# A change to a kernel

A Trainium2 kernel in raw Bass. Each change is traced through the code before it is run; then its result is given, and at the end why.

## The inputs

From the reference program:

~~~python
D_MODEL = 1024
BATCH = 1
SEQ = 256
DEPTH = 2
MIX_WIDTH = D_MODEL
SSD_HEADS = 8
SSD_HEAD_DIM = 64
SSD_INNER = SSD_HEADS * SSD_HEAD_DIM
SSD_GROUPS = 2
SSD_STATE = 128
SSD_CONV = 4
SSD_CHUNK = 256
SSD_XBC = SSD_INNER + 2 * SSD_GROUPS * SSD_STATE
SC_HEADS = 4
SC_HEAD_DIM = 64
SC_WIDTH = SC_HEADS * SC_HEAD_DIM
SC_CONV = 3
NSA_HEADS = 4
NSA_HEAD_DIM = 64
NSA_WIDTH = NSA_HEADS * NSA_HEAD_DIM
NSA_KV = NSA_HEAD_DIM
CMP_BLOCK = 32
CMP_STRIDE = 16
CMP_HIDDEN = 128
SEL_BLOCK = 64
SEL_TOPK = 16
SEL_LOCAL = 2
WINDOW = 512
Q_BLOCK = 128
ROPE_THETA = 10000.0
D_FF = 2752
FFN_CONV = 3
EPS = 1e-6
NEG = -1e30
FORCE = 1e9
IN_SIZES = (SSD_INNER, SSD_XBC, SSD_HEADS, SC_WIDTH, SC_WIDTH, SC_WIDTH, NSA_WIDTH,
            NSA_KV, NSA_KV, NSA_KV, NSA_KV, NSA_KV, NSA_KV, 3 * NSA_HEADS)
N_IN = sum(IN_SIZES)
GRID_W = 64
CTX_LEN = 256
N_MIXERS = 4
N_MOD = 9
D_FF_2 = 2816
ROPE_BASE = 10000.0
ROPE_DIM = 64
NEG_INF = -1e30
MLA_HEADS = 8
MLA_Q_RANK = 512
MLA_NOPE = 128
def setup_inputs(seed=0):
    out = dict(first_inputs(seed))
    for name, value in second_inputs(seed + 1).items():
        if name != "x":
            out[name + "_2"] = value
    return out
def setup_inputs(seed=0):
    import zlib
    import numpy as np
    out = dict(_drawn_inputs(seed))
    spreads = {}
    factors = {'ssd_d': 5.875,
     'ssd_norm_w': 3.509,
     'cmp_k_pos': 8.0,
     'cmp_v_pos': 8.0,
     'ffn_norm_w': 3.17,
     'ffn_conv_b': 3.16,
     'final_norm_w': 2.776,
     'mod_b_2': 2.872,
     'norm_g_2': 8.0,
     'final_norm_g_2': 2.802,
     'mla_q_norm_2': 8.0,
     'mla_kv_norm_2': 8.0,
     'swa_sink_2': 8.0}
    for name, (base, spread) in spreads.items():
        noise = np.random.default_rng([zlib.crc32(name.encode()), seed]).standard_normal(out[name].shape)
        drawn = base * np.exp(spread * noise) if base else spread * noise
        out[name] = jnp.asarray(drawn.astype(out[name].dtype))
    for name, factor in factors.items():
        out[name] = (out[name] * factor).astype(out[name].dtype)
    return out
~~~

## The kernel

This version passes the check below. Parts that the changes do not touch are left out, as marked.

~~~python
from contextlib import ExitStack
import concourse.bass as bass
import numpy as np
from concourse import mybir
F32 = mybir.dt.float32
F32R = mybir.dt.float32r
ALU = mybir.AluOpType
ACT = mybir.ActivationFunctionType
AXX = mybir.AxisListType.X
P = 128
DM = 1024
KD = DM // P
T = 256
EPS = 1e-6
NEG = -1e30
LAYERS = 2
# ... lines 17 to 21 left out
FF1_UP = [f"l{_l}_up" for _l in range(LAYERS)]
CMP_BLOCK, CMP_STRIDE, N_CMP = 32, 16, 15
TM = HEADS + 64 + 64 + 12
U_KCVC, U_VCKC, U_KS, U_KW, U_Q, U_SCB, U_SCC, U_SCH, U_XBC, U_Z, U_TILES = 0, 1, 2, 3, 4, 6, 8, 10, 12, 20, 24
PAD = 3
UW = PAD + T
# ... lines 28 to 37 left out
MOD_PANELS = LAYERS * N_MOD * DM // MODW
MOD_FIRST, MOD_COUNT = {"mod": 0}, {"mod": MOD_PANELS}
CHUNKS = LAYERS * N_MOD * KD
STAGES = []
for _l in range(LAYERS):
# ... lines 43 to 59 left out
THIN_DOWN = [f"l{_l}_down" for _l in range(LAYERS)]
# ... lines 61 to 90 left out
for _l in range(LAYERS):
    WHOLE_AFTER[f"l{_l}_in", IN_ORDER[6]] = [(f"l{_l}_cmp", n) for n in range(2)]
STREAM = ([(name, count, width, True) for name, count, width in STAGES] + [("mod", MOD_PANELS, KD * MODW, False)]
          + [(f"l{l}_cmp", 2, PANEL, False) for l in range(LAYERS)] + [(f"mla_pair{p}", 2, PAIR_W, False) for p in range(4)])
# ... lines 95 to 107 left out
for _k, (_name, _n, _) in enumerate(ORDER):
# ... lines 109 to 112 left out
NORMS = (([whole_norm(KD), whole_norm(4), whole_norm(KD)] * LAYERS)[1:] + [whole_norm(KD, T, 2 * T), whole_norm(KD, 0, 2 * T)]
         + [BY_STREAM, whole_norm(2, 0, 2 * T), whole_norm(4, 0, 2 * T)] + [BY_STREAM] * 3 + [whole_norm(KD)] * 2)
def table(widths):
    out, at = {}, 0
# ... lines 117 to 120 left out
PARAMS, PARAM_W = table(
    [(f"{n}{l}", w) for l in range(LAYERS) for n, w in (
# ... lines 123 to 125 left out
    + [("final1", KD), ("cond", KD * 2), ("mod_norm", LAYERS * 3 * KD), ("mod_b", LAYERS * N_MOD * KD),
       ("final2", KD), ("q_norm", 4), ("kv_norm", 2), ("sink", SWA_HEADS)])
CONSTS, CONST_W = table([("ident", P), ("tri", 2 * T), ("rot", P), ("cos1", T), ("sin1", T), ("cos2", T), ("sin2", T),
# ... lines 129 to 132 left out
        self.at = {}
    def take(self, name, n):
        base = self.at.get(name, 0)
        self.at[name] = base + n
        return base
class Chain:
    def __init__(self, eng, sem):
        self.eng, self.sem, self.n = eng, sem, 0
    def __call__(self, ins):
        self.n += 1
        ins.then_inc(self.sem, 1)
        self.eng.wait_ge(self.sem, self.n)
# ... lines 145 to 160 left out
    at = KD * P if (name, n) == raws_of(name, 1)[-1] and name.endswith("_in") else 0
# ... lines 162 to 166 left out
ENTERED = {at: i + 1 for i, at in enumerate(ENTERED)}
# ... lines 168 to 173 left out
def two_blocks(nc, xT, ctxT, params_d, consts_d, weights, out_d):
    ctx = ExitStack()
    with ctx:
# ... lines 177 to 185 left out
        def S(name):
            if name not in sems:
                sems[name] = ctx.enter_context(nc.semaphore(name))
            return sems[name]
# ... lines 190 to 195 left out
        h_wide = [sb(f"h_{n}", [P, KD, 2 * T], F32R, at=H + 16384 * i) for i, n in enumerate(("hi", "lo"))]
        h_thin = [sb(f"hx_{n}", [P, KD, T], F32R, at=H + 8192 * i) for i, n in enumerate(("hi", "lo"))]
        raw_in = [sb(f"raw_{n}", [P, KD - 1, RAW_W], F32R, at=H + 16384 + 7232 * i) for i, n in enumerate(("hi", "lo"))]
# ... lines 199 to 215 left out
        modT = sb("modT", [P, LAYERS * N_MOD * KD, 2])
# ... lines 217 to 234 left out
        decays = [sb(f"decays{i}", [P, 2, 384], at=H + at) for i, at in enumerate((16384, 29696))]
# ... lines 236 to 243 left out
        raw_end = [sb(f"raw_end_{n}", [P, RAW_W], F32R, at=A + 6144 + 2048 * i) for i, n in enumerate(("hi", "lo"))]
        cond_diag = sb("cond_diag", [P, 2, 512], at=A + 4096)
        cva = sb("cva", [P, 2, 2, T], at=H)
        raw_last = [sb(f"raw_last_{n}", [P, T], F32R, at=H + 4096 + 1024 * i) for i, n in enumerate(("hi", "lo"))]
# ... lines 248 to 260 left out
        bank = [ctx.enter_context(nc.psum_tensor(f"bank{b}", [P, 512], F32)) for b in range(8)]
# ... lines 262 to 264 left out
        def con(name, a=0, b=None):
            at, w = CONSTS[name]
            return consts[:, at + a:at + (w if b is None else b)]
# ... lines 268 to 271 left out
        ident = con("ident")
        U, at = region(0, U_TILES, UW)
        xc, at = region(at, 8, T)
        xdt, at = region(at, 2, INNER)
        yss = U[:, 0:4, PAD:UW]
        nsa_y = U[:, 4:6, PAD:UW]
        krq, at = region(at, 4, T)
        tm, at = region(at, 2, TM)
        acsT, at = region(at, T)
        nPCT, at = region(at, 2, P)
        lat_hi = sb("lat_hi", [P, 6, 512], F32R, at=M)
        lat_lo = [sb(f"lat_lo{i}", [P, 3, 512], F32R, at=H + 16384 * i + 10240) for i in range(2)]
        key_rope, at = region(6 * 512, 512)
# ... lines 285 to 295 left out
        sq_q, at = region(KD * 2 * T, 8, T)
        sq_qrot, at = region(at, 8, T)
        sq_k, at = region(at, SWA_KV, 512)
        sq_v, at = region(at, 4, T)
# ... lines 300 to 305 left out
        def lat_unit(u):
            p, b = u // 4, u % 4
            return p, b, slice(b * P, (b + 1) * P), 512 if b < 2 else T
        def h_of(N):
            return h_wide if N > T else h_thin
        def raw_of(k, shifted=False):
            if k == KD - 1:
                return raw_end if shifted else raw_last
            return [x[:, k, :] for x in raw_in]
        def hidden(half, N):
            return half[:, :].rearrange("p (n t) -> p n t", t=N)
        def mod(l, c, k, s):
            q = (l * N_MOD + c) * KD + k
            return modT[:, q, s:s + 1]
        def ctx_scaled(k):
            return sil[:, k % 2, k // 2 % 2 * T:k // 2 % 2 * T + T]
        def part_bank(m, s):
            return bank[6] if (m, s) == (KD - 2, 1) else bank[4] if s else bank[4 + m % 2]
        mla_out_bank = bank[2][:, :]
        swa_out_bank = bank[0][:, 0:T]
        def out_bank(m):
            return bank[(0, 2, 3, 4, 5, 6, 0, 2)[m]]
        def token_sum(b):
            return bank[7][:, 4 * b:4 * b + 4]
        rstd_spread = bank[7][:, T:2 * T]
        def head_sum(b):
            return bank[1][:, 4 * b:4 * b + 4]
        head_rstd = bank[1][:, T:2 * T]
        def in_bank(j):
            return bank[(j + 1) % 2 if j < 9 else 0]
        halves = (slice(0, 64), slice(64, P))
        def compressed(u):
            return bank[1][:, 0:2 * N_CMP] if u else bank[2][:, T:T + 2 * N_CMP]
        def nsa_unit(u):
            i, b = u // 2, u % 2
# ... lines 341 to 346 stand in the diff
        @block.sync
        def _(sp):
            for q in (0, 2, 3):
                sp.dma_start(res[:, 2 * q:2 * q + 2, 0:T], xT[:, 2 * q:2 * q + 2, :]).then_inc(S(f"x_in{q}"), 16)
            sp.sem_inc(S("raw_free"), RAW)
            for k, (name, n, width) in enumerate(ORDER):
                if (name, n) == ("l0_in", IN_ORDER[3]):
                    sp.dma_start(params[:, KD:PARAM_W], params_d[:, KD:PARAM_W]).then_inc(S("params_in"), 16)
                if (name, n) == ("l0_in", IN_ORDER[4]):
                    sp.dma_start(consts[:, P:CONST_W], consts_d[:, P:CONST_W]).then_inc(S("consts_in"), 16)
                if (name, n) == ("l0_out", 0):
                    sp.dma_start(res[:, :, T:2 * T], ctxT).then_inc(S("ctx_in"), 16)
                sp.wait_ge(S("raw_free"), k + 1)
                slot = raw_slot(name, n)
                src = weights[name][n]
                if name == "mod":
                    src = weights[name][n * P:(n + 1) * P].rearrange("q p k -> q (p k)")
                begin = FRONT_HALVES[0][1] if k == 0 else 0
                if begin:
                    sp.dma_start(raw[slot][:, 0:begin], src[:, 0:begin]).then_inc(S("front_landed"), 16)
                sp.dma_start(raw[slot][:, begin:width], src[:, begin:width]).then_inc(S(f"landed{slot}"), 16)
            for i in range(KD // 2):
                sp.wait_ge(S("final_out"), 2 * i + 2)
                sp.dma_start(out_d[:, 2 * i:2 * i + 2, :], normed_f[:, 2 * i:2 * i + 2, 0:T]).then_inc(S("stored"), 16)
            sp.wait_ge(S("stored"), 16 * (KD // 2))
        @block.gpsimd
        def _(pool):
            for n in inv:
                nc.gpsimd.memset(inv[n][:, :], 1.0 / n).then_inc(S("fills"), 1)
            nc.gpsimd.memset(eps[:, :], EPS).then_inc(S("fills"), 1)
            nc.gpsimd.memset(eps_squared[:, :], EPS * EPS).then_inc(S("fills"), 1)
            def short_products(l):
                pool.wait_ge(S("in_scaled"), 8 * l + 7)
                pool.wait_ge(S("in_evac"), 10 * l + 10)
                for t in range(2):
                    cc = U[:, U_SCC + t, PAD:UW]
                    nc.gpsimd.tensor_tensor(cc, cc, U[:, U_SCH + t, PAD:UW], ALU.mult).then_inc(S("short_prod"), 1)
# ... lines 384 to 389 left out
            for i, (squares, adds, a, b) in enumerate(NORMS):
# ... lines 391 to 398 left out
                if i % 3 == 0 and i // 3 < LAYERS:
# ... lines 400 to 402 left out
        def _(pe):
            tally = Tally()
            take = tally.take
            def mm(out, lhsT, rhs, start, stop):
                return nc.tensor.matmul(out, lhsT, rhs, start=start, stop=stop, skip_group_check=True)
# ... lines 408 to 435 left out
            def cols(w, a, n=P):
                return both(w, slice(None), slice(a, a + n))
# ... lines 438 to 488 left out
            def norm_by_stream():
# ... lines 490 to 492 left out
                def one(s):
                    at = slice(s * T, (s + 1) * T)
# ... lines 495 to 523 left out
            def first_panels(name, order, ready, sums, sums_at=4):
                ws = {}
                for s in order:
                    at = slice(s * T, (s + 1) * T)
                    for n in range(2):
                        for k in range(KD):
# ... lines 530 to 533 left out
                            for half in range(2):
                                last = mm3(bank[2 * n + half][:, at], cols(ws[n], (half * KD + k) * P),
                                           both(h_wide, slice(None), k, at), k == 0, k == KD - 1)
# ... lines 537 to 540 left out
            def project_by_stream(name, ready):
# ... lines 542 to 544 left out
                for n in range(KD // 2):
                    w = panel(name, n)
                    for s, at in ((0, slice(0, T)), (1, slice(T, 2 * T))) if n == KD // 2 - 1 else ((0, slice(0, 2 * T)),):
                        for t in range(2):
# ... lines 549 to 554 left out
                            for k in range(0 if m else MLA_OUT_BEGUN, KD):
                                if m == 0:
                                    ready(k)
                                last = mm3(o[:, at], cols(w, (t * KD + k) * P), both(h, slice(None), k, at),
# ... lines 559 to 566 left out
            def down_by_stream(name, mid_base):
# ... lines 568 to 570 left out
                def tile(m, w, k, at, s=0):
                    return mm3(part_bank(m, s)[:, at], cols(w, k * P), both(f, slice(None), k, at), k == 0, k == HALF_FF - 1)
                ws = []
                for m in range(KD):
# ... lines 575 to 577 left out
                    for k in range(HALF_FF):
                        if m == 0 and k in (0, HALF_FF - 1):
                            pe.wait_ge(S("ff_mid"), mid_base + HALF_FF - (0 if k else 1))
                        last = tile(m, ws[m], k, slice(0, 2 * T if m < KD - 2 else T))
                    last.then_inc(S("panels_used" if m < KD - 2 else "part_done"), 1)
                for m in (KD - 2, KD - 1):
                    if m == KD - 1:
                        pe.wait_ge(S("res_done"), b + KD - 1)
                    for k in range(HALF_FF):
                        last = tile(m, ws[m], k, slice(T, 2 * T), 1)
# ... lines 588 to 591 left out
            def project(name, N, ready):
                b = take("res_done", KD)
                h = h_of(N)
                for n in range(KD // 2):
                    w = panel(name, n)
                    for t in range(2):
# ... lines 598 to 600 left out
                        for k in range(0 if m else SWA_OUT_BEGUN, KD):
                            if m == 0:
                                ready(k)
                            last = mm3(bank[4 + t][:, 0:N] if m else swa_out_bank, cols(w, (t * KD + k) * P),
                                       both(h, slice(None), k), k == 0, k == KD - 1)
                        last.then_inc(S("panels_used" if t else "half_panel"), 1)
            def down(name, N, mid_base):
# ... lines 608 to 611 left out
                for n in [panel_at(name, step) for step in range(KD * per)]:
# ... lines 613 to 616 left out
                    for k in range(HALF_FF):
# ... lines 618 to 622 left out
                        else:
                            last = mm3(bank[4 + m % 2][:, 0:N], cols(w, k * P), both(f, slice(None), at), *edges)
                    last.then_inc(S("panels_used"), 1)
            def up(name, count, N, sem, ready=None, first=0):
                b = take(sem, count)
                h = h_of(N)
                for n in range(first, count):
                    w = panel(name, n)
                    if n >= 2:
                        pe.wait_ge(S(sem), b + n - 1)
                    for half in range(2):
                        o = bank[2 * (n % 2) + half][:, 0:N]
                        for k in range(KD):
                            if ready and n == half == 0:
                                ready(k)
                            last = mm3(o, cols(w, (half * KD + k) * P), both(h, slice(None), k), k == 0, k == KD - 1)
# ... lines 639 to 694 left out
            def mixers(l):
# ... lines 696 to 698 left out
                e = take("in_evac", 10)
# ... lines 700 to 703 left out
                for k in range(KD):
# ... lines 705 to 709 left out
                    for tb in range(2):
                        o, x = bank[2 + tb][:, 0:T], both(h, slice(None), k, slice(tb * P, (tb + 1) * P))
# ... lines 712 to 741 left out
                    if l == 0:
                        pe.wait_ge(S("cond_diag"), 4 * i + 4)
                        if i == 0:
                            pe.wait_ge(S("rstd_kept"), 1)
                        else:
                            pe.wait_ge(S("cond_act"), i)
                        mm(bank[7][:, :], inv[1024][:, :], cond_diag[:, i % 2, :], True, True).then_inc(S("cond_spread"), 1)
                held = {}
                def taken(i):
                    if 3 <= i < 10 or i == 11:
                        pe.wait_ge(S("in_scaled"), q + (i - 2 if i < 10 else 8))
                    else:
                        pe.wait_ge(S("in_evac"), e + min(i, 9) + 1)
                def in_steps(a, b):
                    for i in range(a, b):
                        j, t, k = i // 16, i // 8 % 2, i % 8
                        if t == k == 0:
                            held[0] = panel(L + "_in", IN_ORDER[j])
                            if j >= 3:
                                taken(j - 1 if j > 9 else j - 2)
                        last = mm3(in_bank(j)[:, t * T:(t + 1) * T], cols(held[0], (t * KD + k) * P),
                                   both(h, slice(None), k), k == 0, k == KD - 1)
                        if t and k == KD - 1:
                            last.then_inc(S("panels_used"), 1)
                in_steps(32, 34)
                if l == 0:
                    pe.wait_ge(S("ident_in"), 16)
                spread_rstd(l)
                in_steps(34, 42)
                spread_condition(0)
                in_steps(42, 50)
# ... lines 773 to 782 stand in the diff
                a = dtw[:, 7, :].rearrange("p (b h) -> p b h", b=2)
                d = take("dt_ready", 1)
                pe.wait_ge(S("dt_ready"), d + 1)
                tri = con("tri").rearrange("p (b t) -> p b t", b=2)
                mm(bank[5][:, 0:HEADS], tri[:, 0, 0:P], a[:, 0, :], True, True)
                mm(bank[5][:, 8:16], tri[:, 0, P:T], a[:, 0, :], True, False)
                mm(bank[5][:, 8:16], tri[:, 1, P:T], a[:, 1, :], False, True)
                for at in (0, 32):
                    mm(bank[5][at:at + HEADS, T:2 * T], a[:, 0, :], tri[:, 0, :], True, False)
                for at in (0, 32):
                    last = mm(bank[5][at:at + HEADS, T:2 * T], a[:, 1, :], tri[:, 1, :], False, True)
                last.then_inc(S("cumulated"), 1)
                in_steps(72, 80)
                spread_condition(3)
                in_steps(80, 96)
                tk = take("tpos_ready", 1)
                pe.wait_ge(S("tpos_ready"), tk + 1)
                pe.wait_ge(S("raw_free"), RAW_AT[L + "_cmp", 0] + RAW)
                ws = [whole(L + "_cmp", c) for c in range(2)]
                for i in range(CMP_BLOCK // 2):
                    for c in range(2):
                        rows, at = 64 * c + 32 * (i % 2), (16 * c + i) * N_CMP
                        last = mm(bank[6][rows:rows + 32, 0:P], tpos[:, at:at + 32], ws[c][:, i * P:(i + 1) * P], i < 2, i >= 14)
                        if i == 15:
                            last.then_inc(S("raw_free"), 1)
                x, d, n0 = 8 * l, 4 * l, 4 * l
                def scores(u):
                    i, _, qs, W = nsa_unit(u)
                    if u == 0:
                        pe.wait_ge(S("kv_ready"), l + 1)
                    else:
# ... lines 814 to 816 left out
                    for r in range(2):
                        for h2, rows in enumerate(halves):
                            mm(bank[2 + h2][:, r * W:(r + 1) * W], krq[rows, 2 + i, qs], krq[rows, r ^ h2, 0:W], True, True)
                    mm(compressed(u), krq[:, 2 + i, qs], kc[:, :, :].rearrange("p h n -> p (h n)"), True,
# ... lines 821 to 845 left out
                def spread(t):
# ... lines 847 to 852 left out
                    for h2, at in enumerate((0, 32)):
# ... lines 854 to 856 left out
                def head_pair(t):
# ... lines 858 to 861 left out
                    for kb, to, at in ((0, slice(0, T), slice(0, T)), (1, slice(P, T), slice(T, 384))):
                        for h2, rows in enumerate(halves):
                            hh = 2 * t + h2
                            last = mm(o[rows, to], xdt[:, kb, hh * 64:(hh + 1) * 64], p[:, h2, at], kb == 0, kb == 1)
# ... lines 866 to 883 left out
                def product(u):
# ... lines 885 to 887 left out
                    for h2, rows in enumerate(halves):
                        mm(o[rows, 0:P], vc[:, :], nPCT[0:N_CMP, h2, :], True, False)
                    for c in range(2 * b + 2):
                        branch, kb = divmod(c, b + 1)
                        for h2, rows in enumerate(halves):
                            last = mm(o[rows, 0:P], tm[:, kb, 8 + 64 * branch:72 + 64 * branch],
# ... lines 894 to 898 left out
                def out_part(n, ks):
                    for t in range(2):
                        for k in ks:
# ... lines 902 to 906 left out
                            last = mm3(out_bank(2 * n + t)[:, 0:T], cols(ws[n], (t * KD + k) * P), both(h, slice(None), k),
# ... lines 908 to 968 left out
            for l in range(LAYERS):
                mixers(l)
                ffn1_raw(l)
                if l == LAYERS - 1:
# ... lines 973 to 978 left out
            for i, n in ((2, 1), (3, 3)):
                w = panel("mla_down", n)
                pe.wait_ge(S("lat_evac"), i - 1)
                for t in range(2 if n < 3 else 1):
                    for k in range(KD):
                        last = mm3(bank[2 * (i % 2) + t][:, :], cols(w, (t * KD + k) * P), both(h, slice(None), k),
# ... lines 985 to 990 left out
            for b4 in range(4):
                blk = slice(b4 * P, (b4 + 1) * P)
# ... lines 993 to 996 left out
            mm(bank[4][:, 0:T], con("rot"), key_rope[:, 0:T], True, True).then_inc(S("rotated"), 1)
# ... lines 998 to 1014 left out
            def pair_keys(p):
# ... lines 1016 to 1022 left out
                for t in range(2, 4):
                    tile_free(p, t)
                    for tb in range(2):
                        b4 = 2 * (t - 2) + tb
                        o, blk = pair_bank(p, t)[:, tb * T:(tb + 1) * T], slice(b4 * P, (b4 + 1) * P)
# ... lines 1028 to 1041 left out
            def pair_rot(p):
                _, qr, _, _, _ = pairs[p % 2]
                pe.wait_ge(S("pair_evac"), 7 * p + 7)
                mm(rot_bank(p)[:, 0:T], con("rot"), qr[:, 0:T], True, True).then_inc(S("pair_rot"), 1)
            def lat_scores(u):
# ... lines 1047 to 1054 left out
                if b < 2:
                    for h2, rows in enumerate(halves):
                        mm(bank[h2][:, 0:T], qrot[rows, q], key_rope[rows, 0:T], False, False)
                for h2, rows in enumerate(halves):
                    last = mm(bank[h2][:, W - T:W], qr[rows, q], key_rope[rows, T:2 * T], False, True)
# ... lines 1060 to 1083 left out
            def mla_out_begin(a, b):
                w = panel("mla_o", 0)
                for k in range(a, b):
                    mla_out_ready(k)
                    mm3(mla_out_bank, cols(w, k * P), both(h, slice(None), k), k == 0, False)
# ... lines 1089 to 1110 left out
            def rotate(g):
                if g >= 2:
                    pe.wait_ge(S("swa_rope"), g - 1)
                for t in range(2):
                    turn = mm(bank[4 + g % 2][:, t * T:(t + 1) * T], con("rot"),
                              sq_q[:, 2 * g + t, :] if g < 4 else sq_k[:, 2 * t, 0:T], True, True)
                turn.then_inc(S("swa_rot"), 1)
            def swa_scores(u):
# ... lines 1119 to 1126 left out
                for a, x in ((0, sq_qrot), (T, sq_q)):
                    for h2, rows in enumerate(heads):
                        last = mm(bank[2 * (u % 2) + h2][:, a:a + T], x[rows, i, q],
                                  sq_k[rows, i // 4 * 2 + (i // 2 % 2 ^ h2), a:a + T], True, True)
                last.then_inc(S("swa_scored"), 1)
            for n in range(7):
# ... lines 1133 to 1135 left out
                if n == 0:
                    for k in range(KD):
# ... lines 1138 to 1140 left out
                        for t in range(2):
                            last = mm3(bank[0][:, t * T:(t + 1) * T], cols(w, (t * KD + k) * P),
                                       both(h, slice(None), k, slice(0, T)), k == t == 0, k == KD - 1)
                        if k == 4:
                            sums(1)
                for t in range(2) if n else ():
                    if n < 4:
                        for k in range(KD):
                            if n == 1 and t == 0 and k == KD // 2:
                                panel("swa_qkv", n)
                            last = mm3(bank[n % 2][:, t * T:(t + 1) * T], cols(w, (t * KD + k) * P),
                                       both(h, slice(None), k, slice(0, T)), k == 0, k == KD - 1)
                    elif n < 6:
                        if t:
                            continue
                        for k in range(KD):
                            if n == 4:
                                ready(1, k)
                            last = mm3(bank[2 * (n % 2)][:, :], cols(w, k * P), both(h, slice(None), k),
                                       k == 0, k == KD - 1)
                    else:
                        for tb in range(2):
# ... lines 1163 to 1168 left out
                            for k in range(KD):
# ... lines 1170 to 1172 left out
                                last = mm3(bank[6 + t][:, tb * T:(tb + 1) * T],
                                           both(h, slice(None), k, slice(c * P, (c + 1) * P)), cols(w, k * T, T),
# ... lines 1175 to 1188 left out
            def swa_products(u):
# ... lines 1190 to 1195 left out
                for c in range(4):
                    for h2, rows in enumerate(heads):
                        last = mm(bank[6 + u % 2][rows, 0:P], sq_v[:, c, i // 2 * 64:(i // 2 + 1) * 64],
# ... lines 1199 to 1202 left out
            def swa_out_begin(a, b):
                w = panel("swa_o", 0)
                for k in range(a, b):
                    swa_out_ready(k)
                    mm3(swa_out_bank, cols(w, k * P), both(h_thin, slice(None), k), k == 0, False)
# ... lines 1208 to 1221 left out
            norm_by_token(LAYERS, 0)
        @block.scalar
        def _(act):
# ... lines 1225 to 1277 left out
            def second_high(i):
                part, half = divmod(i, 2)
                s = half_slot("l1_in", 1)
                if part == 0:
# ... lines 1282 to 1284 left out
                    at = slice(half * KD // 2 * P, (half + 1) * KD // 2 * P)
                    run(w_hi[s][:, at], raw[raw_slot("l1_in", 1)][:, at], ACT.Copy)
                else:
                    if half == 0:
                        act.wait_ge(S(f"landed{raw_slot('l1_in', 2)}"), landed_value("l1_in", 2))
                    ks = slice(half * KD // 2, (half + 1) * KD // 2)
# ... lines 1291 to 1333 left out
            def enter(after, tools, shift, first=True, x_done=None, c_half=None):
                _, part, root = tools
                b = take("norm_scaled", 2 * KD)
                def tile(n):
                    s, k = divmod(n, KD)
                    at = slice(s * T, (s + 1) * T)
# ... lines 1340 to 1374 left out
            def first_input():
                slot, s = raw_slot("l0_in", 0), half_slot("l0_in", 0)
                for i in range(4):
# ... lines 1378 to 1382 left out
                    at = slice(*FRONT[i])
# ... lines 1384 to 1418 left out
            def ffn1(l, after):
# ... lines 1420 to 1425 left out
                if l == LAYERS - 1:
# ... lines 1427 to 1440 left out
                def tile(n, ahead):
# ... lines 1442 to 1455 left out
                    if l == LAYERS - 1 and 12 <= n < 12 + KD:
# ... lines 1457 to 1462 left out
                if l < LAYERS - 1:
# ... lines 1464 to 1533 left out
            def mixers(l):
                L = f"l{l}"
                if l == 0:
                    first_input()
                    high("l0_in", 1)
                    take("norm_sum", 1)
                sums = take("norm_sum", 0)
                q = take("in_scaled", 8)
                e = take("in_evac", 10)
                x = take("xbc_conv", 8)
                def evacuate(j):
                    n = IN_ORDER[j]
                    src = in_bank(j)[:, :].rearrange("p (a t) -> p a t", a=2)
                    u = U[:, 2 * n - 2:2 * n, PAD:UW]
                    if 3 <= j < 9:
                        act.wait_ge(S("in_scaled"), q + j - 2)
                    else:
                        panel_done(L + "_in", n)
                    if j == 0:
                        act.wait_ge(S("rstd_ready"), l + 1)
                        for tb in range(2):
                            last = run(tm[:, tb, :], bank[2 + tb][:, 0:TM], ACT.Identity, scale=rstd[:, tb:tb + 1])
                    elif j == 1:
                        last = run(U[:, U_KCVC:U_KS + 1:2, PAD:UW], src, ACT.Copy)
                    elif j in (7, 8):
                        last = run(u, u, ACT.Silu)
                    elif j in (2, 10):
                        last = run(u, src, ACT.Copy)
                    else:
                        for t in range(2):
                            p = 2 * (j - 3) + t
# ... lines 1565 to 1570 stand in the diff
                    act.wait_ge(S("xbc_conv"), x + t + 1)
                    run(xc[:, t, :], xc[:, t, :], ACT.Silu).then_inc(S("xbc_ready"), 1)
                def conditions(first, end):
                    for i in range(first, end if l == 0 else first):
                        if i >= 8 and i % 4 == 0:
                            act.wait_ge(S("cond_spread"), i // 4 - 1)
                        run(cond_diag[:, i // 4 % 2, i % 4 * P:(i % 4 + 1) * P], ident, ACT.Copy,
                            scale=par("cond", i, i + 1)).then_inc(S("cond_diag"), 1)
                def condition(i):
                    if l == 0:
                        rows = cond[:, :, :].rearrange("p s (q k) -> p s q k", k=KD)
                        act.wait_ge(S("cond_spread"), i + 1)
                        for j in range(4):
                            k, s = divmod(4 * i + j, 2)
                            last = run(rows[:, s, :, k], bank[7][:, j * P:(j + 1) * P], ACT.Silu, scale=float(DM))
                        last.then_inc(S("cond_act"), 1)
                ahead(0)
                root_by_token(sums)
                evacuate(0)
                if l == 0:
                    act.wait_ge(S("params_in"), 16)
                    act.wait_ge(S("ident_in"), 16)
                conditions(0, 8)
                act.wait_ge(S("dt_raw"), l + 1)
                run(dtw[:, 1, :], dtw[:, 0, :], ACT.Exp, scale=-1.0).then_inc(S("dt_exp"), 1)
                run(gate[:, :, :], tm[:, :, 136:148], ACT.Exp, scale=-1.0).then_inc(S("dt_exp"), 1)
                run(ea[:, :], par(f"a_log{l}"), ACT.Exp).then_inc(S("dt_exp"), 1)
                evacuate(1)
                ahead(1)
                condition(0)
                conditions(8, 12)
# ... lines 1602 to 1663 left out
                def out(u):
                    i, _, qs, _ = nsa_unit(u)
                    act.wait_ge(S("nsa_prod"), n0 + u + 1)
                    run(nsa_y[:, i, qs], bank[6 + u % 2][:, 0:P], ACT.Copy).then_inc(S("nsa_out"), 1)
# ... lines 1668 to 1711 left out
                for at, i in enumerate((1, 0)):
# ... lines 1713 to 1729 left out
            for l in range(LAYERS):
                mixers(l)
                ffn1(l, f"l{l + 1}_in" if l + 1 < LAYERS else "m0a_up0")
# ... lines 1733 to 1882 left out
        def _(dve):
# ... lines 1884 to 1895 left out
            def front_low(name, i):
# ... lines 1897 to 1902 left out
                s, at = half_slot(name, 0), slice(*FRONT_HALVES[i])
# ... lines 1904 to 2001 left out
            def enter(after, gate_of, gain, shift, landed, first=True, x_done=None, c_half=None):
# ... lines 2003 to 2005 left out
                def add(k, s):
                    at = slice(s * T, (s + 1) * T)
# ... lines 2008 to 2013 left out
                def scaled(n):
                    s, k = divmod(n, KD)
                    at = slice(s * T, (s + 1) * T)
                    V.scalar_tensor_tensor(normed_f[:, k, at], res[:, k, at], gain(k, s), rstd[:, at], ALU.mult,
                                           ALU.mult).then_inc(S("norm_scaled"), 1)
                def split_low(n):
                    s, k = divmod(n, KD)
                    at = slice(s * T, (s + 1) * T)
# ... lines 2022 to 2059 left out
            def normed(K, N, src, dst, gain, sem):
                rms(K, N)
                for k in range(K):
                    V.scalar_tensor_tensor(dst(k), src(k), gain(k), rstd[:, 0:N], ALU.mult,
                                           ALU.mult).then_inc(S(sem), 1)
# ... lines 2065 to 2102 left out
            def ffn1(l, after):
# ... lines 2104 to 2174 left out
                if l < LAYERS - 1:
# ... lines 2176 to 2178 left out
            def down_to_streams(name, after):
# ... lines 2180 to 2183 left out
                def split_low(n):
                    k, at = n % KD, slice(T, 2 * T) if n < KD else slice(0, T)
# ... lines 2186 to 2317 left out
            def rope(out, x, rot, cos, sin, n, sem, work):
# ... lines 2319 to 2321 left out
                link(V.tensor_tensor(r, rot, s, ALU.mult))
                x2 = work[:, 1, 0:n * T].rearrange("p (a t) -> p a t", a=n)
                link(V.tensor_tensor(x2, x, c, ALU.mult))
                V.tensor_tensor(out, r, x2, ALU.add).then_inc(S(sem), 1)
                dve.wait_ge(S(sem), take(sem, 1) + 1)
            def mixers(l):
# ... lines 2328 to 2330 left out
                else:
                    second_input(KD - 1)
                low(f"l{l}_in", 1)
                e, scaled = take("in_evac", 10), take("in_scaled", 8)
                roots = take("rms_done", 1)
                dve.wait_ge(S("rms_done"), roots + 1)
                V.reciprocal(rstd[:, 0:2], rstd[:, 0:2]).then_inc(S("rstd_ready"), 1)
                dve.wait_ge(S("norm_split"), split_done)
                V.memset(tpos[:, CMP_BLOCK * N_CMP:], 0.0)
                link(V.memset(U[:, U_SCC:U_Z, 0:PAD], 0.0))
                ex, x, z, z2, p, dt = (dtw[:, i, :] for i in (1, 2, 3, 4, 5, 6))
                def dt_biased():
                    dve.wait_ge(S("in_evac"), e + 1)
                    b2 = par(f"dt_bias{l}").unsqueeze(1).to_broadcast([P, 2, HEADS])
                    link(V.tensor_tensor(x.rearrange("p (b h) -> p b h", b=2), tm[:, :, 0:HEADS], b2, ALU.add))
                    V.scalar_tensor_tensor(dtw[:, 0, :], x, -1.0, x, ALU.mult, ALU.max).then_inc(S("dt_raw"), 1)
                def dt_soft():
                    dve.wait_ge(S("dt_exp"), 3 * l + 3)
                    link(V.tensor_scalar(z, ex, 2.0, None, ALU.add))
                    link(V.reciprocal(z, z))
                    link(V.tensor_tensor(z, z, ex, ALU.mult))
                    link(V.tensor_tensor(z2, z, z, ALU.mult))
                    link(V.tensor_scalar(p, z2, 1.0 / 17, None, ALU.mult))
                    for c in (15, 13, 11, 9, 7, 5, 3):
                        link(V.scalar_tensor_tensor(p, p, 1.0 / c, z2, ALU.add, ALU.mult))
                    link(V.scalar_tensor_tensor(p, p, 1.0, z, ALU.add, ALU.mult))
                    link(V.tensor_scalar(x, x, 0.0, None, ALU.max))
                    link(V.scalar_tensor_tensor(dt, p, 2.0, x, ALU.mult, ALU.add))
                    e2 = ea[:, :].unsqueeze(1).to_broadcast([P, 2, HEADS])
                    V.scalar_tensor_tensor(dtw[:, 7, :].rearrange("p (b h) -> p b h", b=2),
                                           dt.rearrange("p (b h) -> p b h", b=2), -1.0, e2, ALU.mult,
# ... lines 2362 to 2369 stand in the diff
                    xs = ropet[:, 1, :].rearrange("p (a t) -> p a t", a=2)
                    V.tensor_tensor(rs, r, sin, ALU.mult)
                    link(V.tensor_tensor(xs, x, cos, ALU.mult))
                    return rs, xs
                def turning():
                    dve.wait_ge(S("consts_in"), 16)
# ... lines 2376 to 2386 stand in the diff
                        V.tensor_tensor(pick[:, :, :], parts[:, :, 0, 0:N_CMP], parts[:, :, 1, 0:N_CMP], ALU.add)
                    low_rows, high_rows = halves
                    V.tensor_tensor(kvr[low_rows, :], rs[low_rows, 0, :], xs[low_rows, 0, :], ALU.add)
                    V.tensor_tensor(kvr[high_rows, 0:T - 1], rs[low_rows, 0, 1:T], xs[low_rows, 0, 1:T], ALU.add)
                    V.tensor_tensor(kvv[low_rows, :], U[high_rows, U_KCVC, PAD:UW], rstd_of[high_rows, :], ALU.mult)
                    V.tensor_tensor(kvv[high_rows, 0:T - 1], U[high_rows, U_KCVC, PAD + 1:UW], rstd_of[high_rows, 1:T],
                                    ALU.mult)
                    return rs, xs
                def key_tiles(rs, xs):
                    low_rows, high_rows = halves
                    V.tensor_tensor(krq[:, 0, :], rs[:, 1, :], xs[:, 1, :], ALU.add)
                    V.tensor_tensor(krq[low_rows, 1, :], rs[high_rows, 1, :], xs[high_rows, 1, :], ALU.add)
                    link(V.tensor_tensor(krq[high_rows, 1, :], rs[low_rows, 1, :], xs[low_rows, 1, :], ALU.add))
                    for c, kv in enumerate((kvr, kvv)):
                        tok = kv[:, :].rearrange("p (n j) -> p j n", j=CMP_STRIDE)
                        for half in range(2):
                            i = slice(8 * half, 8 * half + 8)
                            ps = par(f"pos{l}", 16 * c, 16 * c + 16)[:, i].unsqueeze(2).to_broadcast([P, 8, N_CMP])
                            ins = V.tensor_tensor(tpos_of[:, c, i, :], tok[:, 0:CMP_STRIDE:2, half:half + N_CMP], ps,
                                                  ALU.add)
                    ins.then_inc(S("tpos_ready"), 1)
                def conv(t):
                    dve.wait_ge(S("in_evac"), e + 4 + t // 2)
                    c = xc[:, t, :]
                    w = par(f"conv_w{l}", 4 * t, 4 * t + 4)
                    u = U[:, U_XBC + t, :]
                    link(V.scalar_tensor_tensor(c, u[:, 2:2 + T], w[:, 2:3], c, ALU.mult, ALU.add))
                    link(V.scalar_tensor_tensor(c, u[:, 1:1 + T], w[:, 1:2], c, ALU.mult, ALU.add))
                    V.scalar_tensor_tensor(c, u[:, 0:T], w[:, 0:1], c, ALU.mult, ALU.add).then_inc(S("xbc_conv"), 1)
                def short_conv(t):
                    cc = U[:, U_SCC + t, :]
# ... lines 2418 to 2423 left out
                def short_gate(t):
                    dve.wait_ge(S("in_scaled"), scaled + 8)
                    V.tensor_tensor(sct[:, t, :], sct[:, t, :], U[:, U_SCB + t, PAD:UW], ALU.mult).then_inc(S("sc_ready"), 1)
# ... lines 2427 to 2431 left out
                def scale_in(j):
# ... lines 2433 to 2435 left out
                    V.tensor_tensor(U[:, 2 * n - 2:2 * n, PAD:UW], in_bank(j)[:, :].rearrange("p (a t) -> p a t", a=2), x,
# ... lines 2437 to 2452 left out
                rs, xs = keys()
                in_low(5)
                scale_in(3)
                key_tiles(rs, xs)
# ... lines 2457 to 2474 left out
                for h2, rows in enumerate(halves):
                    V.tensor_copy(kc[rows, h2, :], bank[6][rows, 160:160 + N_CMP])
# ... lines 2477 to 2484 left out
                causal = con("causal").rearrange("p (b t) -> p b t", b=2)
                cadd = con("cmp_add").rearrange("p (b t) -> p b t", b=2)
                keep = con("cmp_keep").rearrange("p (b t) -> p b t", b=2)
                tri = con("tri").rearrange("p (b t) -> p b t", b=2)
# ... lines 2489 to 2530 left out
                def out(t):
                    dve.wait_ge(S("ssd_y"), d + t + 1)
                    if t == 2:
                        dve.wait_ge(S("in_evac"), e + 9)
                    link(V.scalar_tensor_tensor(yss[:, t, :], xc[:, t, :], par(f"d_skip{l}", t, t + 1),
                                                bank[6 + t % 2][:, 0:T], ALU.mult, ALU.add))
                    V.tensor_tensor(yss[:, t, :], yss[:, t, :], U[:, U_Z + t, PAD:UW], ALU.mult).then_inc(S("ssd_out"), 1)
# ... lines 2538 to 2589 left out
                def y_low(k):
                    dve.wait_ge(S("ssd_high"), y2 + k + 1)
                    V.tensor_tensor(h_thin[1][:, k, :], yss[:, k, :], h_thin[0][:, k, :].bitcast(F32),
                                    ALU.subtract).then_inc(S("mixed"), 1)
                scale_y(0)
                mixed_low(1)
                scale_y(1)
                y_low(0)
                scale_y(2)
                y_low(1)
                scale_y(3)
                y_low(2)
                y_low(3)
                mixed_low(3)
                low(f"l{l}_out", 1)
                project_raw(f"l{l}_out", f"l{l}_up", lambda k: par(f"ffn_norm{l}", k, k + 1), at=out_bank)
            for l in range(LAYERS):
                mixers(l)
                ffn1(l, f"l{l + 1}_in" if l + 1 < LAYERS else "m0a_up0")
            ffn2_wide("m0a", 0, 2, "mla_down", (0, 3))
            low("mla_down", 1)
            normed(2, 2 * T, lambda k: lat[:, 4 + k, :], lambda k: lat[:, 4 + k, :],
                   lambda k: par("kv_norm", k, k + 1), "lat_normed")
            low("mla_down", 3)
            low("mla_pair0", 1)
            panel_done("mla_down", 3)
            def latent_split(k, hi, n, sem):
                dve.wait_ge(S(hi), n + 1)
                V.tensor_tensor(latent_low(k), lat[:, k, :], lat_hi[:, k, :].bitcast(F32), ALU.subtract).then_inc(S(sem), 1)
            for k in range(2):
                latent_split(4 + k, "kv_high", k, "kv_low")
# ... lines 2621 to 2627 stand in the diff
            link(V.reciprocal(q_scale[:, 0, :], q_scale[:, 0, :]))
            V.tensor_scalar(q_scale[:, 1, :], q_scale[:, 0, :], 192 ** -0.5, None, ALU.mult)
            V.tensor_scalar(q_scale[:, 2, :], q_scale[:, 0, :], -(192 ** -0.5), None, ALU.mult)
            link(V.memset(sq_sum[:, :], 0.0))
            def pair_rope(p):
                qn, qr, qrot, kn, vv = pairs[p % 2]
                dve.wait_ge(S("pair_rot"), p + 1)
                rope(qrot.unsqueeze(1), qr[:, 0:T].unsqueeze(1), rot_bank(p)[:, 0:T].unsqueeze(1), con("cos2"),
                     con("sin2"), 1, "pair_rope", sq)
            def lat_max(u):
                _, b, _, W = lat_unit(u)
                dve.wait_ge(S("lat_scored"), u + 1)
                s = stat[:, u % 2, :]
                for h2 in range(2):
                    ins = V.tensor_tensor_reduce(latP[:, u % 2, h2, 0:W], bank[h2][:, 0:W], sq_sum[:, 0:W], 1.0, -3e38,
                                                 ALU.add, ALU.max, s[:, h2:h2 + 1])
                link(ins)
                V.tensor_scalar(s[:, 2:4], s[:, 0:2], q_scale[:, 2, b:b + 1], None, ALU.mult).then_inc(S("lat_max"), 1)
            def lat_probs(u):
                W = lat_unit(u)[3]
                dve.wait_ge(S("lat_exp"), 2 * u + 2)
                s = stat[:, u % 2, :]
                link(V.reciprocal(s[:, 6:8], s[:, 4:6]))
                for h2 in range(2):
                    p = latP[:, u % 2, h2, 0:W]
                    V.tensor_scalar(p, p, s[:, 6 + h2:7 + h2], None, ALU.mult).then_inc(S("lat_probs"), 1)
            def lat_low(u):
                p, _, q, _ = lat_unit(u)
                dve.wait_ge(S("lat_high"), u + 1)
                V.tensor_tensor(h_wide[1][:, 2 * p:2 * p + 2, q], bank[6 + u % 2][:, 0:T].rearrange("p (h t) -> p h t", h=2),
                                h_wide[0][:, 2 * p:2 * p + 2, q].bitcast(F32), ALU.subtract).then_inc(S("lat_low"), 1)
# ... lines 2659 to 2693 left out
            def swa_rope(g):
                dve.wait_ge(S("swa_rot"), g + 1)
                rot = bank[4 + g % 2][:, :].rearrange("p (a t) -> p a t", a=2)
                rope(sq_qrot[:, 2 * g:2 * g + 2, :], sq_q[:, 2 * g:2 * g + 2, :], rot, con("cos2"), con("sin2"), 2,
                     "swa_rope", swr)
            def swa_keys():
# ... lines 2700 to 2705 left out
                rot = bank[4][:, :].rearrange("p (a t) -> p a t", a=2)
                rs, xs = (swr[:, i, :].rearrange("p (a t) -> p a t", a=2) for i in range(2))
                V.tensor_tensor(rs, rot, con("sin2").unsqueeze(1).to_broadcast([P, 2, T]), ALU.mult)
                link(V.tensor_tensor(xs, plain[:, :, 0:T], con("cos2").unsqueeze(1).to_broadcast([P, 2, T]), ALU.mult))
                V.tensor_tensor(swapped[low_rows, :, 0:T], rs[high_rows, :, :], xs[high_rows, :, :], ALU.add)
                V.tensor_tensor(swapped[high_rows, :, 0:T], rs[low_rows, :, :], xs[low_rows, :, :], ALU.add)
                V.tensor_tensor(plain[:, :, 0:T], rs, xs, ALU.add).then_inc(S("swa_rope"), 1)
# ... lines 2713 to 2716 left out
            window = con("window").rearrange("p (b t) -> p b t", b=2)
# ... lines 2718 to 2763 left out
            rms_by_token(LAYERS)
# ... lines 2765 to 2786 left out
def constants():
    c = np.zeros((P, CONST_W), np.float32)
    def put(name, v):
        at, w = CONSTS[name]
# ... lines 2791 to 2796 left out
    put("rot", (i[:, None] ^ 32) == i[None, :])
# ... lines 2798 to 2818 left out
def kernel(**inputs):
# ... lines 2820 to 2824 left out
        at, w = PARAMS[name]
        par[:v.shape[0], at:at + w] = v.reshape(v.shape[0], -1)
    def rows(v):
        return np.broadcast_to(v, (P,) + v.shape)
    w = {}
    mods = a["mod_w_2"].reshape(LAYERS, KD, P, N_MOD * DM // MODW, MODW).transpose(0, 3, 2, 1, 4).reshape(
# ... lines 2831 to 2833 left out
    for l in range(LAYERS):
# ... lines 2835 to 2851 left out
        put(f"dt_bias{l}", rows(a["ssd_dt_bias"][l]))
        put(f"a_log{l}", rows(a["ssd_a_log"][l]))
# ... lines 2854 to 2863 left out
        for j, s in enumerate("ab"):
# ... lines 2865 to 2881 left out
    put("sink", rows(a["swa_sink_2"][0]))
# ... lines 2883 to 2917 left out
~~~

## The check

Each version is built for the chip and then run in the instruction-level simulator with its race detector on. The run must end, and the outputs must be finite and agree with the reference within bounds. A version can fail by a data race, a semaphore race, a deadlock, NaN or inf, wrong values, a read of memory that it has not written, or a refusal by the build. The simulator fills memory that was never written with NaN and refuses most reads of bytes that still belong to an earlier tile. The race detector takes semaphore waits and drains, with what follows from them, as order. Queue order serves between TensorE's matmuls and transposes, except in the row-tile case below; on another engine it does not order a compute instruction's write after an earlier compute instruction's read, whatever the distance. It also counts as data races, when nothing orders them, two engines on one PSUM bank and 32-partition quadrant, reads included; two matmuls from different row tiles of one tiling mode into one bank and quadrant; and two Pool instructions in which different Q7 cores both read or both write the same 16 partitions, the cores being counted from each operand's start partition. A wait on an engine's compute instruction covers its earlier compute instructions. Most reads of SBUF or PSUM bytes last written under another tensor's name are refused, padding included.

## Change 1, to the kernel above

~~~diff
--- before.py
+++ after.py
@@ -341,6 +341,10 @@
             return i, b, slice(b * P, (b + 1) * P), (b + 1) * P
         def swa_unit(u):
             return u // 2, u % 2, slice(u % 2 * P, (u % 2 + 1) * P), halves
+        def swapped_rows(queue, out, x, sem):
+            for to in range(4):
+                a, b = slice(32 * to, 32 * to + 32), slice(32 * (to ^ 1), 32 * (to ^ 1) + 32)
+                queue.dma_start(out(a), x(b)).then_inc(S(sem), 16)
         def streams(n):
             return [(s, s * T) for s in range(n // T)]
         block = ctx.enter_context(nc.Block())
@@ -773,10 +777,6 @@
                 spread_condition(1)
                 in_steps(50, 56)
                 pe.wait_ge(S("consts_in"), 16)
-                pe.wait_ge(S("in_evac"), e + 3)
-                for i, t in enumerate((U_KCVC, U_KS, U_Q, U_Q + 1)):
-                    last = mm(bank[2 + i // 2][:, (i % 2) * T:(i % 2 + 1) * T], con("rot"), U[:, t, PAD:UW], True, True)
-                last.then_inc(S("rotated"), 1)
                 in_steps(56, 64)
                 spread_condition(2)
                 in_steps(64, 72)
@@ -1565,6 +1565,12 @@
                             last = run(xc[:, p, :], u[:, t, :], ACT.Identity, scale=par(f"conv_w{l}", 4 * p + 3, 4 * p + 4),
                                        bias=par(f"conv_b{l}", p, p + 1))
                     last.then_inc(S("in_evac"), 1)
+                    if j in (1, 2):
+                        act.wait_ge(S("in_evac"), e + j + 1)
+                        to = 2 * j - 2
+                        swapped_rows(act, lambda rows: krq[rows, to:to + 2, :],
+                                     lambda rows: U[rows, U_KCVC:U_KS + 1:2, PAD:UW] if j == 1 else U[rows, U_Q:U_Q + 2, PAD:UW],
+                                     "in_swapped")
                 def ahead(j):
                     high(*((L + "_in", IN_ORDER[j + 2]) if j + 2 < IN_PANELS else (L + "_out", j + 2 - IN_PANELS)))
                 def silu_xbc(t):
@@ -2362,8 +2368,8 @@
                                            ALU.mult).then_inc(S("dt_ready"), 1)
                     link(V.tensor_scalar(gate[:, :, :], gate[:, :, :], 1.0, None, ALU.add))
                     link(V.reciprocal(gate[:, :, :], gate[:, :, :]))
-                def turned(x, bank_at):
-                    r = bank[bank_at][:, :].rearrange("p (a t) -> p a t", a=2)
+                def turned(x, at):
+                    r = krq[:, at:at + 2, :]
                     sin = turns[:, 0, :].unsqueeze(1).to_broadcast([P, 2, T])
                     cos = turns[:, 1, :].unsqueeze(1).to_broadcast([P, 2, T])
                     rs = ropet[:, 0, :].rearrange("p (a t) -> p a t", a=2)
@@ -2376,11 +2382,12 @@
                     V.tensor_tensor(turns[:, 0, :], con("sin1"), rstd_of, ALU.mult)
                     link(V.tensor_tensor(turns[:, 1, :], con("cos1"), rstd_of, ALU.mult))
                 def queries():
-                    rs, xs = turned(U[:, U_Q:U_Q + 2, PAD:UW], 3)
+                    dve.wait_ge(S("in_swapped"), 128 * (l + 1))
+                    rs, xs = turned(U[:, U_Q:U_Q + 2, PAD:UW], 2)
                     link(V.tensor_tensor(krq[:, 2:4, :], rs, xs, ALU.add))
                 def keys():
-                    dve.wait_ge(S("rotated"), l + 1)
-                    rs, xs = turned(U[:, U_KCVC:U_KS + 1:2, PAD:UW], 2)
+                    dve.wait_ge(S("in_swapped"), 128 * l + 64)
+                    rs, xs = turned(U[:, U_KCVC:U_KS + 1:2, PAD:UW], 0)
                     if l == 0:
                         parts = ident.rearrange("p (c j n) -> p c j n", c=2, j=2)
                         V.memset(kc[:, :, :], 0.0)
@@ -2621,7 +2628,7 @@
             low("mla_pair0", 0)
             for k in range(4):
                 latent_split(k, "q_high", k, "q_low")
-            dve.wait_ge(S("rotated"), LAYERS + 1)
+            dve.wait_ge(S("rotated"), 1)
             rope(key_rope[:, 0:T].unsqueeze(1), key_rope[:, 0:T].unsqueeze(1), bank[4][:, 0:T].unsqueeze(1), con("cos2"),
                  con("sin2"), 1, "key_rope", sq)
             dve.wait_ge(S("rms_done"), take("rms_done", 1) + 1)
~~~

### Trace

1. The diff, hunk by hunk.
 - New helper `swapped_rows`: four DMAs of 32 partitions each, every one adding 16 to one semaphore.
 - PE: removes `wait_ge(in_evac, e + 3)`, the four `rot` matmuls into banks 2 and 3, and the increment of `rotated`.
 - ACT `evacuate(j)`: for j 1 and 2, a wait on `in_evac`, then four DMAs into `krq[rows, 0:2]` or `krq[rows, 2:4]`, all on `in_swapped`.
 - DVE `turned`: reads `krq[:, at:at+2, :]` in place of a PSUM bank.
 - DVE `queries` waits `in_swapped` for 128*(l+1); `keys` waits for 128*l+64.
 - DVE, later: `rotated` is awaited at 1 in place of LAYERS + 1.

2. Is the permutation the same? `put("rot", (i[:, None] ^ 32) == i[None, :])` gives out[m] = x[m ^ 32]. The helper has to=0: rows 0..31 from 32..63; to=1: 32..63 from 0..31; to=2: 64..95 from 96..127; to=3: 96..127 from 64..95. That is m ^ 32 over all 128 rows. For j=1 the source `U_KCVC:U_KS + 1:2` is tiles 0 and 2, shape [32, 2, 256], and the destination `krq[rows, 0:2, :]` has the same shape. For j=2 the source is tiles 4 and 5. The values are right.

3. Are the DMAs legal? Source and destination are both SBUF, both fp32 on the face of `region` and `U`, with partitions in dim 0 and a contiguous last dim of 256. The Trainium skill's DMA page allows plain DMAs from ACT (HWDGE). Nothing casts. The descriptor count is 64 runs per DMA, far from 65,535. This closes.

4. Do the DMAs read finished data? `last.then_inc(S("in_evac"), 1)` is on the final instruction of `evacuate(j)`, and ACT then waits for e + j + 1: e+2 for j=1, e+3 for j=2. One increment per j in order gives exactly these values, with e = 0 in layer 0 and 10 in layer 1. The DMA is issued after that wait, so the read of U follows its write.

5. Who else touches the sources afterwards? `nsa_y = U[:, 4:6, PAD:UW]` overlays the U_Q tiles. ACT writes it in `out(u)` after `nsa_prod`, which depends on scores read from `krq`. The final query values come from `queries`, whose wait of 128*(l+1) counts all eight DMAs of the layer. The Q source reads are therefore over before that overwrite. In layer 1, `evacuate(1)` waits for an l1_in panel, later than all of layer 0's mixer.

6. Writes to `krq`. `turned` issues `rs` from krq and then `link(V.tensor_tensor(xs, ...))`; that wait covers the earlier `rs` instruction too. `key_tiles` and `queries` write krq only afterwards. In layer 1 the DMA follows PE's l1_in matmuls, which follow layer 0's score matmuls on PE's queue. The write-after-read side closes where both kinds of wait cover what they claim.

7. Does the removed PE wait leave a hole? In the printed steps `in_steps(50, 56)` and `in_steps(56, 64)` stay in j=3, whose bank was claimed at i=48 through `taken(1)`. At i=64, j=4 calls `taken(2)`, which waits for `in_evac` e + 3. That is the same value as the removed wait. Banks 2 and 3 now have fewer users; the score matmuls into them wait for `kv_ready`. `rotated` is now incremented only by the key_rope matmul, so the value 1 matches.

8. Now the counts of `in_swapped`. Layer 0: j=1 contributes 4 × 16 = 64, j=2 another 64, total 128. Layer 1: 192 after j=1 if all of it is counted first, then 256. `keys` waits 64 and 192; `queries` waits 128 and 256. The totals are reachable, so no deadlock arises from them.

9. Can the wait for 64 be met by anything other than the j=1 DMAs? It needs j=2's DMAs to be kept from issuing until `keys` has passed its wait, or until j=1's have completed. ACT issues j=1's four DMAs and continues: `ahead(1)`, `condition(0)`, `conditions(8, 12)`, and on to `evacuate(2)`. None of those printed lines waits for `in_swapped`. `evacuate(2)` waits with `panel_done(L + "_in", n)`, meaning PE's j=2 panel, and then for its own `in_evac` e + 3.

10. Could PE's j=2 panel depend on `keys`? j=2 is steps 32 to 47. PE there waits for `ident_in`, and for `rstd_kept`, `cond_diag` and similar in `spread_rstd` and `spread_condition`; `rotated` and `in_swapped` are not among the printed waits. Its bank claim for j ≥ 3 is through `taken`. On DVE, `keys()` comes before `in_low(5)`, `scale_in(3)` and `key_tiles`, and it is `scale_in(3)` that feeds ACT's `evacuate(3)`. The first printed feedback from after `keys` thus reaches ACT at j=3, after j=2's DMAs are issued. Some lines between j=1 and j=2 on ACT are left out, but the diff adds no wait there and `in_swapped` is a new name, awaited only by DVE.

11. Does the queue supply the order? Both groups go out on ACT's HWDGE queue. The Trainium skill's DMA page states that completion is not FIFO per issuing engine, and that two DMAs in flight sharing one semaphore can let a wait pass before the earlier has landed, because the later one's engine completions fill the count. Here 32 partitions spread over 16 engines, so each DMA's 16 arrives in units. With eight DMAs in flight, engine completions of a j=2 DMA can stand in for units that a j=1 DMA still lacks, so the count can reach 64 while part of a j=1 block is unwritten. `dve.wait_ge(S("in_swapped"), 128 * l + 64)` can therefore be met by different increments. The same holds for 192 in layer 1.

12. The wait for 128*(l+1) does not share the problem: layer l+1's DMAs cannot issue until that layer's panel, so 128 requires all eight. The consequence of the bad wait is a possible unordered read of `krq[:, 0:2]` by DVE against the DMA write, but the root is the shared counter.

13. Weighing. Permutation, legality, U ordering, PSUM banks and the renumbered `rotated` close. The one fault is the intermediate wait on a semaphore fed by two groups of independently completing DMAs, with nothing printed holding back the second. The forecast is a semaphore race at `keys`, layer 0; the data race on krq is its companion and would be the second choice. A pass would require the detector to treat one queue's DMAs as completing in order.

Verdict before the run: it fails with a semaphore race (chance of passing: 13 in 100).

### Result

The version failed with a semaphore race.

~~~text
SemaphoreRace: DVE (I-19067) waits for semaphore $206 in_swapped >= 64, which can be met by Activation (I-16174) (incremented it to 16), Activation (I-16175) (incremented it to 32), Activation (I-16176) (incremented it to 48), Activation (I-16177) (incremented it to 64) and also by Activation (I-16194) (incremented it to 80), Activation (I-16195) (incremented it to 96), Activation (I-16196) (incremented it to 112), Activation (I-16197) (incremented it to 128): on hardware the wait may pass after either.
~~~

## Trying a fix

Step 11 found it: the DVE wait for 64 in `keys` counts I-16174 to I-16177, the four DMAs of j=1, while I-16194 to I-16197 are those of j=2, issued unheld. ACT must wait for the first group before issuing the second, in both layers.

~~~diff
--- before.py
+++ after.py
@@ -1569,4 +1569,6 @@
                         act.wait_ge(S("in_evac"), e + j + 1)
                         to = 2 * j - 2
+                        if j == 2:
+                            act.wait_ge(S("in_swapped"), 128 * l + 64)
                         swapped_rows(act, lambda rows: krq[rows, to:to + 2, :],
                                      lambda rows: U[rows, U_KCVC:U_KS + 1:2, PAD:UW] if j == 1 else U[rows, U_Q:U_Q + 2, PAD:UW],
~~~

The j=2 increments now come after the j=1 increments that 64 and 192 count, so neither wait can be met otherwise. The j=1 DMAs are already issued and need nothing from the new wait, so no cycle arises; the totals stay 128 and 256, and no semaphore is added. The remaining risk is a data race on `krq` or `U` that this first message hid, chiefly against left-out users of those bytes in layer 1. Chance of passing: 77 in 100.

The patched version passed the check.

The run confirms that holding the j=2 group until `in_swapped` reaches 128 * l + 64 removes the semaphore race and shows no further fault; the patched version was not run on a chip. The patch cures the fault and keeps the change. It gives up the overlap of the two DMA groups, and holds ACT's later work in `evacuate(2)` and after it until the j=1 group has landed. One semaphore per group should do without that hold.

## Why change 1 failed

The deciding rule is in the DMA page of the Trainium skill: completion is not FIFO per issuing engine, and DMAs in flight that share a semaphore can fill each other's count. For such DMAs, an increment that a wait did not count is safe only when it comes after the wait or after the increments that the wait counted.

Before the change, `rotated` rose by one a layer, on the last of four matmuls in PE's queue, so its value stood for all four.

A chip would be exposed to the same fault, since that page reports stale reads on trn2 from two in-flight DMAs sharing a semaphore. Stale values from this kernel were not observed in any run shown.

The trace in hindsight. The forecast was right. Steps 9 to 11 decided it. Step 5 left a gap: it treats `nsa_y` over the query tiles but not `yss = U[:, 0:4, PAD:UW]`, which lies over the j=1 sources. DVE writes that later than its wait in `keys`, so with a sound wait the gap closes. Steps 9 and 10 leaned on left-out ACT and PE lines; the message settles that doubt, since it lists the later four increments as able to meet the wait. The patched version clears the permutation, operand and `rotated` doubts of steps 2, 3 and 7 for the check. The companion race on `krq` in step 12 does not show there either.

To carry over. When groups of DMAs share a semaphore, check each wait for an intermediate total: if a later group's increments are ordered neither after that wait nor after the earlier group's increments, the count does not identify the earlier group, even on one queue.
